# A change to a kernel

A Trainium2 kernel in raw Bass. Each change is traced through the code before it is run; then its result is given, and at the end why.

## The inputs

From the reference program:

~~~python
D_MODEL = 1024
BATCH = 1
SEQ = 256
DEPTH = 1
CHUNK = 64
Q_BLOCK = 128
SB_HEADS = 8
SB_HEAD_DIM = 64
DA_HEADS = 4
DA_HEAD_DIM = 64
SB_WIDTH = SB_HEADS * SB_HEAD_DIM
DA_WIDTH = DA_HEADS * 2 * DA_HEAD_DIM
IN_WIDTH = 3 * SB_WIDTH + 3 * DA_WIDTH
N_BRANCH = 2
ROPE_THETA = 500000.0
ROPE_DIM = DA_HEAD_DIM // 4
D_FF = ((8 * D_MODEL // 3 + 255) // 256) * 256
EPS = 1e-6
NEG_INF = -1e30
DEPTH_2 = 2
N_A = DEPTH_2 // 2
N_B = DEPTH_2 - N_A
RMS_EPS = 1e-6
FOX_HEADS = 16
FOX_HEAD_DIM = D_MODEL // FOX_HEADS
FOX_WIDTH = FOX_HEADS * FOX_HEAD_DIM
MLA_HEADS = 16
MLA_NOPE = 64
MLA_ROPE = 32
MLA_V = 64
KV_RANK = 4 * MLA_V
Q_RANK = 12 * MLA_V
ROPE_THETA_2 = 10000.0
D_FF_2 = ((8 * D_MODEL // 3 + 255) // 256) * 256
_drawn_inputs = setup_inputs
def setup_inputs(seed=0):
    out = dict(first_inputs(seed))
    for name, value in second_inputs(seed + 1).items():
        if name != "x":
            out[name + "_2"] = value
    return out
def setup_inputs(seed=0):
    import zlib
    import numpy as np
    out = dict(_drawn_inputs(seed))
    spreads = {}
    factors = {'g_q': 4.433,
     'g_k': 5.702,
     'lam_q1': 8.0,
     'lam_k2': 2.751,
     'g_sub': 4.644,
     'b_gate': 8.0,
     'g_ffn': 3.568,
     'attn_norm_2': 6.24,
     'ffn_norm_2': 3.477,
     'kv_norm_2': 8.0,
     'ckv_norm_2': 8.0,
     'cq_norm_2': 8.0,
     'final_norm_2': 2.785}
    for name, (base, spread) in spreads.items():
        noise = np.random.default_rng([zlib.crc32(name.encode()), seed]).standard_normal(out[name].shape)
        drawn = base * np.exp(spread * noise) if base else spread * noise
        out[name] = __import__('jax').numpy.asarray(drawn.astype(out[name].dtype))
    for name, factor in factors.items():
        out[name] = (out[name] * factor).astype(out[name].dtype)
    return out
~~~

## The kernel

This version passes the check below. Parts that the changes do not touch are left out, as marked.

~~~python
from contextlib import ExitStack
import numpy as np
import concourse.bass as bass
from concourse import mybir
P = 128
TOK = 256
D = 1024
NC = D // P
DFF = ((8 * D // 3 + 255) // 256) * 256
NG = DFF // 256
SLAB = 1024
SLOTS = 6
# ... lines 13 to 16 left out
NORMS = 7
# ... lines 18 to 20 left out
FOX = FFN1 + 6 * NG
FOXO = FOX + 24
FFN2 = FOXO + 8
DQ = FFN2 + 6 * NG
# ... lines 25 to 30 left out
NSLAB = FFN3 + 6 * NG
# ... lines 32 to 43 left out
C_ONES = 128
# ... lines 45 to 59 left out
def trunk(nc, xT_d, slab_d, vec_d, con_d, pos_d, out_d):
    f32, f32r, i32 = mybir.dt.float32, mybir.dt.float32r, mybir.dt.int32
    ALU, ACT = mybir.AluOpType, mybir.ActivationFunctionType
    with ExitStack() as ctx:
        def sb(name, shape, dt=f32):
            return ctx.enter_context(nc.sbuf_tensor(name, shape, dt))
        def sem(name):
            return ctx.enter_context(nc.semaphore(name))
# ... lines 68 to 70 left out
        xT = sb("xT", [P, NC, TOK])
# ... lines 72 to 77 left out
        rB = sb("rB", [P, TOK])
# ... lines 79 to 85 left out
        sumsq = sb("sumsq", [P, TOK])
# ... lines 87 to 108 left out
        low = chunks(arena, 9216, 4)
# ... lines 110 to 123 left out
        ones = span(con, C_ONES, P)
# ... lines 125 to 128 left out
        in_x = [sem(f"in_x{i}") for i in range(4)]
        in_vec, in_con, in_pos, out_done = (sem(n) for n in ("in_vec", "in_con", "in_pos", "out_done"))
        loaded = [sem(f"loaded{i}") for i in range(SLOTS)]
        hi_made, lo_made, slab_done = sem("hi_made"), sem("lo_made"), sem("slab_done")
        x_ready, ahi_ready, alo_ready = sem("x_ready"), sem("ahi_ready"), sem("alo_ready")
        bhi_ready, blo_ready = sem("bhi_ready"), sem("blo_ready")
        sum_done, r_ready, col_done, col_ready = sem("sum_done"), sem("r_ready"), sem("col_done"), sem("col_ready")
        qk_taken, v_taken = sem("qk_taken"), sem("v_taken")
        z_done, z_log, z_sp, z_masked, incl_done, a_exp, a_masked, sbo_done, sbo_hi, sbo_lo = (
            sem(n) for n in ("z_done", "z_log", "z_sp", "z_masked", "incl_done", "a_exp", "a_masked",
                             "sbo_done", "sbo_hi", "sbo_lo"))
        g_taken, g_scaled, g_ready, branch_taken = (sem(n) for n in ("g_taken", "g_scaled", "g_ready", "branch_taken"))
        pair_sq, pair_sum, pair_r, pair_n, rot_done, pair_ready = (
            sem(n) for n in ("pair_sq", "pair_sum", "pair_r", "pair_n", "rot_done", "pair_ready"))
        lam_ready, lamx_ready, lamc_ready = sem("lam_ready"), sem("lamx_ready"), sem("lamc_ready")
        ds_done, ds_taken, ds_exp, dp_ready, dt_done, dt_taken, do_done, do_taken, dms_done, dr_ready, \
            dn_ready, do_hi, do_lo = (
                sem(n) for n in ("ds_done", "ds_taken", "ds_exp", "dp_ready", "dt_done", "dt_taken", "do_done",
                                 "do_taken", "dms_done", "dr_ready", "dn_ready", "do_hi", "do_lo"))
        mix_ready, mhi_ready, mlo_ready = sem("mix_ready"), sem("mhi_ready"), sem("mlo_ready")
        acc_done = sem("acc_done")
        low_taken, gu_taken, gu_scaled, silu_ready, up_taken, ff_made, ffhi_ready, fflo_ready = (
            sem(n) for n in ("low_taken", "gu_taken", "gu_scaled", "silu_ready", "up_taken", "ff_made", "ffhi_ready",
                             "fflo_ready"))
        wf_ready, wfhi_ready, f_done, f_abs, f_log, f_ready, c_done, pick_ready, chi_ready, decay_ready = (
            sem(n) for n in ("wf_ready", "wfhi_ready", "f_done", "f_abs", "f_log", "f_ready", "c_done", "pick_ready",
                             "chi_ready", "decay_ready"))
        s_done, s_taken, p_exp, p_ready, t_done, t_taken, o_done, o_hi, o_lo = (
            sem(n) for n in ("s_done", "s_taken", "p_exp", "p_ready", "t_done", "t_taken", "o_done", "o_hi", "o_lo"))
        epsv_ready, latms_ready, lathi_ready, latlo_ready, latsum_done, latr_ready, latcol_done, latcol_ready = (
            sem(n) for n in ("epsv_ready", "latms_ready", "lathi_ready", "latlo_ready", "latsum_done", "latr_ready", "latcol_done",
                             "latcol_ready"))
        uq_taken, rq_ready, uk_taken, uv_taken, rope_ready, krope_ready = (
# ... lines 162 to 170 stand in the diff
            return 0.125 if g < HEADS else 96.0 ** -0.5
        def latent(i):
            if i < 6:
                return span(vec, V_CQ + i, 1), cq_hi[:, i, :], cq_lo[:, i, :]
            return span(vec, V_CKV + i - 6, 1), ckv_hi[:, i - 6, :], ckv_lo[:, i - 6, :]
        def lat_bank(i):
            return half((4, 0, 1, 2)[i % 4], 0)
        def gain(m, c):
            return span(vec, V_GAIN + 8 * m + c, 1)
        def half(b, i):
            return bank[b][:, i * TOK:(i + 1) * TOK]
        def acc(n):
            return half(n // 2, n % 2)
        QK_BANK, V_BANK = (4, 0, 1, 2), 3
        def qk_half(J, c):
            if J > 4 and c == 0:
                return half(2, 1)
            return half(QK_BANK[c], 0)
        def soft_bank(g):
            return bank[4 if g < HEADS and g % 2 else 6]
        GATE_BANK = (4, 2)
        def branch(s):
            return s % 4, s // 4
        def branch_bank(s):
            return 4 + s // 4 + 2 * (s % 2)
        def da_pair(p):
            return span(arena, (3072, 4096)[p % 2] + 2 * TOK * (p // 2), 2 * TOK)
        def kv_banks(e):
            return ((0, 1), (2, 3), (5, 6), (0, 1))[e]
        def uq_out(h):
            return half((4, 0, 1, 2)[h % 4], 0)
# ... lines 202 to 208 stand in the diff
            for n in range(SLOTS):
                sp.dma_start(stage[:, n, :], slab_d[n]).then_inc(loaded[n], 16)
                if n == 0:
                    sp.dma_start(vec[:, :], vec_d).then_inc(in_vec, 16)
                    for i in range(4):
                        sp.dma_start(xT[:, 2 * i:2 * i + 2, :], xT_d[:, 2 * i:2 * i + 2, :]).then_inc(in_x[i], 16)
                if n == 4:
                    sp.dma_start(con[:, :], con_d).then_inc(in_con, 16)
                    sp.dma_start(pos[:, :], pos_d).then_inc(in_pos, 16)
            def load(n, at):
                sp.wait_ge(lo_made, n + 1 - SLOTS)
                sp.dma_start(stage[:, n % SLOTS, :], slab_d[at]).then_inc(loaded[n % SLOTS], 16)
            def ffn_loads(base):
                for n in range(base, base + 5):
                    load(n, n)
                with sp.Fori(0, NG - 1) as i:
                    for c, shift in enumerate((1, 1, -2, 0, 0, 0)):
                        n = base + 5 + c
                        sp.wait_ge(lo_made, i * SLOTS + (n + 1 - SLOTS))
                        sp.dma_start(stage[:, n % SLOTS, :],
                                     slab_d[bass.ds(i * SLOTS + (n + shift), 1)].rearrange("a p n -> p (a n)")
                                     ).then_inc(loaded[n % SLOTS], 16)
                load(base + 6 * NG - 1, base + 6 * NG - 1)
            for n in range(SLOTS, FFN1):
                load(n, n)
            ffn_loads(FFN1)
            for n in range(FOX, FOXO):
                load(n, n + {1: 1, 2: -1}.get((n - FOX) % 6, 0))
            for n in range(FOXO, FFN2):
                load(n, n)
            ffn_loads(FFN2)
# ... lines 240 to 252 stand in the diff
                return nc.tensor.matmul(out, lhsT, rhs, start=start, stop=True, skip_group_check=True)
            def by_weights(slot, col, out, x_hi, x_lo, start):
                hi, lo = w_hi[:, slot, col:col + P], w_lo[:, slot, col:col + P]
                mm(out, hi, x_hi, start)
                mm(out, hi, x_lo, False)
                return mm(out, lo, x_hi, False)
            def by_tokens(hi, lo, out, x_hi, x_lo, start):
                mm(out, x_hi, hi, start)
                mm(out, x_lo, hi, False)
                return mm(out, x_hi, lo, False)
            def first_column_slabs(n, outs, m):
                pe.wait_ge(lo_made, n + len(outs))
                def product(i, k, low):
                    slot, w = (n + i) % SLOTS, slice(k * P, k * P + P)
                    if low:
                        return mm(outs[i], w_hi[:, slot, w], a_lo[:, k, :], False)
# ... lines 269 to 288 left out
            def row_slab(n, slot, x_hi, x_lo, first, free={}):
                pe.wait_ge(lo_made, n + 1)
                for c in range(NC):
                    if c in free:
                        pe.wait_ge(*free[c])
                    last = by_weights(slot, c * P, acc(c), x_hi, x_lo, first and c % 2 == 0)
                last.then_inc(slab_done, 1)
            def last_rows(n, xs, hi_ready, lo_ready, head=4):
# ... lines 297 to 303 left out
                for c in range(head):
                    by_weights(s0, c * P, acc(c), *xs[0], False)
                pe.wait_ge(*hi_ready[1])
                pe.wait_ge(lo_made, n + 2)
                for c in range(head):
                    mm(acc(c), w_hi[:, s1, c * P:c * P + P], x_hi, False)
                    mm(acc(c), w_lo[:, s1, c * P:c * P + P], x_hi, False)
                pe.wait_ge(*lo_ready[1])
                for c in range(head):
                    ended(c, mm(acc(c), w_hi[:, s1, c * P:c * P + P], x_lo, False))
                for c in range(head, NC):
                    for j, slot in enumerate((s0, s1)):
                        last = by_weights(slot, c * P, acc(c), *xs[j], False)
# ... lines 317 to 319 left out
            def norm_sum(m):
                pe.wait_ge(in_con, 16)
                pe.wait_ge(sq_added, add_index(m) + 7)
                mm(half(7, 0), ones, sumsq[:, :], True).then_inc(sum_done, 1)
# ... lines 324 to 418 left out
            def da_out_sum(h):
                pe.wait_ge(do_taken, h + 1)
                mm(half(1, 0), ones, sq[:, 0:TOK], True).then_inc(dms_done, 1)
            TILES = ((slice(0, 128), slice(0, P), slice(0, P)), (slice(128, 384), slice(P, TOK), slice(0, TOK)))
            def fox_scores(k):
# ... lines 424 to 431 left out
                for out, of_q, of_k in TILES:
                    for b, g, r in heads:
                        r = slice(r.start, r.start + 48)
                        last = mm(b[:, out], pick[r, g:g + 1].to_broadcast([48, P]), decay[r, of_k], False)
# ... lines 436 to 488 left out
            def ffn_round(f, base, i, last=False):
                n, q = base - 1 + 6 * i, 22 * f + 2 * i
                slot = [(base - 1 + c) % SLOTS for c in range(6)]
                for p in range(2):
                    pe.wait_ge(gu_taken, q + p - 1)
                    wide_slab(n + 3 * p, slot[3 * p], bank[4 + 2 * p])
                    pe.wait_ge(ff_made, q + p - 1)
# ... lines 496 to 508 left out
            def ffn(f, base):
                q = 22 * f
                if f:
                    pe.wait_ge(ff_made, q)
# ... lines 513 to 515 left out
                pe.wait_ge(r_ready, 2 * f + 2)
# ... lines 517 to 519 left out
                with pe.Fori(1, NG - 1) as i:
                    ffn_round(f, base, i)
                ffn_round(f, base, NG - 1, last=True)
# ... lines 523 to 530 left out
            for J in range(2):
                for c in range(6):
# ... lines 533 to 536 left out
                    if n == 4:
                        norm_cols(rB, r_ready, 1, bank[7][:, 256:258], col_done)
# ... lines 539 to 576 left out
            for J in range(4, 8):
                for c in range(6):
# ... lines 579 to 582 left out
                    if n == FOX + 2:
                        norm_cols(rB, r_ready, 3, bank[7][:, 256:258], col_done)
# ... lines 585 to 605 left out
            for i in range(9):
# ... lines 607 to 617 left out
                if i == 6:
                    pe.wait_ge(sq_added, add_index(5) - 1)
                    pe.wait_ge(epsv_ready, 1)
                    mm(half(7, 0), ones, sumsq[:, :], True).then_inc(latsum_done, 1)
            pe.wait_ge(latlo_ready, 8)
            for e in range(4):
                m, banks = UK + e, kv_banks(e)
                pe.wait_ge(lo_made, m + 1)
                if e == 2:
                    pe.wait_ge(ff_made, 22 * 2)
# ... lines 628 to 639 left out
                if e == 0:
                    pe.wait_ge(sq_added, add_index(5))
                    pe.wait_ge(latr_ready, 1)
                    mm(half(7, 0), ones, sumsq[:, :], True).then_inc(latsum_done, 1)
# ... lines 644 to 646 left out
                n = UQ + s
                if s == 0:
                    pe.wait_ge(rope_ready, 1)
                pe.wait_ge(lo_made, n + 1)
                for j in range(8):
                    h, b = divmod(8 * s + j, 6)
                    if b == 0 and h == 1:
                        pe.wait_ge(uv_taken, 2)
                    if b == 0 and h == 3:
                        pe.wait_ge(uk_taken, 2)
                    if b == 0 and h >= 4:
                        pe.wait_ge(uq_taken, h - 3)
                    last = by_weights(n % SLOTS, j * P, uq_out(h), cq_hi[:, b, :], cq_lo[:, b, :],
                                      b == 0)
                last.then_inc(slab_done, 1)
                attend(n)
# ... lines 663 to 673 stand in the diff
            steps = [0]
            def chain(ins):
                steps[0] += 1
                ins.then_inc(act_step, 1)
                act.wait_ge(act_step, steps[0])
            def split_hi(n, slot, turn):
                act.wait_ge(loaded[slot], 16 * (turn + 1))
                nc.scalar.activation(w_hi[:, slot, :], stage[:, slot, :], ACT.Copy).then_inc(hi_made, 1)
            def next_hi(n):
                if n + SLOTS < NSLAB:
                    act.wait_ge(slab_done, n + 1)
                    split_hi(n + SLOTS, n % SLOTS, n // SLOTS + 1)
            def inverse_rms(out, sums, count):
                chain(nc.scalar.activation(out, sums, ACT.Ln, scale=1.0 / count, bias=eps[0:out.shape[0], :]))
                return nc.scalar.activation(out, out, ACT.Exp, scale=-0.5)
            def inverse_root(t):
                chain(nc.scalar.activation(t, t, ACT.Ln))
                return nc.scalar.activation(t, t, ACT.Exp, scale=-0.5)
            def log1p_exp(t, sign=1.0):
                chain(nc.scalar.activation(t, t, ACT.Exp, scale=sign))
                return nc.scalar.activation(t, t, ACT.Ln, bias=1.0)
            def square(x, index):
                if index >= 2:
                    act.wait_ge(sq_added, index - 1)
                nc.scalar.activation(sq[:, (index % 2) * TOK:(index % 2 + 1) * TOK], x, ACT.Square
                                     ).then_inc(sq_made, 1)
            def squares(m, chunks_):
                for c in chunks_:
                    if c == 0:
                        nc.scalar.activation(sumsq[:, :], xT[:, c, :], ACT.Square).then_inc(sq_first, 1)
                    else:
                        square(xT[:, c, :], add_index(m) + c - 1)
            def norm_start(m):
                for c in range(NC):
                    act.wait_ge(x_ready, 8 * (m - 1) + c + 1)
                    nc.scalar.activation(a_hi[:, c, :], xT[:, c, :], ACT.Copy, scale=gain(m, c)
                                         ).then_inc(ahi_ready, 1)
                    squares(m, (c,))
            def norm_end(m):
                act.wait_ge(sum_done, m + 1)
                inverse_rms(rB[:, :], half(7, 0), D).then_inc(r_ready, 1)
            def v_out(J, v, n):
# ... lines 716 to 718 left out
                for t in range(2):
                    last = nc.scalar.activation(v[:, t, j * TOK:(j + 1) * TOK], half(V_BANK, t), ACT.Copy,
                                                scale=r_col[:, t:t + 1])
                last.then_inc(v_taken, 1)
            def latent_split(i):
# ... lines 724 to 727 left out
                if i in (0, 6):
                    nc.scalar.activation(sumsq[:, :], raw, ACT.Square).then_inc(sq_first, 1)
                else:
                    square(raw, add_index(5) - 6 + (i - 1 if i < 6 else 5))
                nc.scalar.activation(hi, raw, ACT.Copy, scale=g).then_inc(lathi_ready, 1)
# ... lines 733 to 742 left out
            def sb_out(c):
                act.wait_ge(sbo_done, 2 * c + 2)
                nc.scalar.activation(oa_hi[:, c, :], half(5, 0), ACT.Copy).then_inc(sbo_hi, 1)
            def da_exp(h):
                act.wait_ge(ds_taken, h + 1)
                for e in range(2):
                    for t, cols in enumerate((slice(0, 128), slice(128, 384))):
                        i = 2 * e + t
                        last = nc.scalar.activation(soft_p[:, e, cols], soft_s[:, e, cols], ACT.Exp, scale=0.125,
                                                    bias=s_neg[:, i:i + 1], accum_out=s_sum[:, i:i + 1])
                last.then_inc(ds_exp, 1)
            def da_turned(h):
                act.wait_ge(dt_done, h + 1)
                nc.scalar.activation(soft_t[:, h % 2, :], bank[0][:, 0:384], ACT.Copy).then_inc(dt_taken, 1)
            def da_squares(h):
                act.wait_ge(do_done, h + 1)
                nc.scalar.activation(o_raw[:, h % 2, :], half(5, 0), ACT.Copy)
                nc.scalar.activation(sq[:, 0:TOK], half(5, 0), ACT.Square).then_inc(do_taken, 1)
# ... lines 761 to 763 left out
            def da_out(h):
                act.wait_ge(dn_ready, h + 1)
                nc.scalar.activation(ob_hi[:, h, :], tmp[:, 5, :], ACT.Copy).then_inc(do_hi, 1)
            def exps(g):
                act.wait_ge(s_taken, g + 1)
                for t, cols in enumerate((slice(0, 128), slice(128, 384))):
                    i = 2 * (g % 2) + t
                    last = nc.scalar.activation(soft_p[:, g % 2, cols], soft_s[:, g % 2, cols], ACT.Exp,
                                                scale=soft_scale(g), bias=s_neg[:, i:i + 1],
                                                accum_out=s_sum[:, i:i + 1])
                last.then_inc(p_exp, 1)
            def turned(g):
                act.wait_ge(t_done, g + 1)
                nc.scalar.activation(soft_t[:, g % 2, :], bank[7][:, 0:384], ACT.Copy).then_inc(t_taken, 1)
            def out_hi(k):
                act.wait_ge(o_done, 2 * k + 2)
                nc.scalar.activation((fo_hi if k < 8 else mo_hi)[:, k % 8, :], half(5, 0), ACT.Copy).then_inc(o_hi, 1)
# ... lines 781 to 808 left out
            def ff_high(q, p):
                act.wait_ge(ff_made, q + 1)
                nc.scalar.activation(ff_hi[:, p, :], tmp[:, 4 + p, :], ACT.Copy).then_inc(ffhi_ready, 1)
            def low_out(n, i):
                act.wait_ge(slab_done, n + 1)
                nc.scalar.activation(low[:, i, :], half(4 + (0, 2, 1, 3)[i], 1), ACT.Copy).then_inc(low_taken, 1)
            def ffn_first(f, base):
                q = 22 * f
                for c in range(5):
                    n = base + c
                    if c == 1:
                        norm_end(2 * f + 1)
# ... lines 821 to 836 left out
            def ffn_round(f, base, i, last=False):
                for c in range(5 if last else 6):
# ... lines 839 to 849 left out
                    if not last or n + SLOTS < NSLAB:
                        act.wait_ge(slab_done, n + 1)
                        split_hi(n + SLOTS, slot, i + (base - 1 + c) // SLOTS + 1)
            def ffn(f, base):
                ffn_first(f, base)
                with act.Fori(1, NG - 1) as i:
                    ffn_round(f, base, i)
                ffn_round(f, base, NG - 1, last=True)
                nc.scalar.preload_act_table_set("natural_log_exp_and_others")
            def after_rows(base, m):
                norm_start(m)
# ... lines 861 to 865 left out
            for c in range(NC):
                if c % 2 == 0:
                    act.wait_ge(in_x[c // 2], 16)
                nc.scalar.activation(a_hi[:, c, :], xT[:, c, :], ACT.Copy, scale=gain(0, c)).then_inc(ahi_ready, 1)
# ... lines 870 to 872 left out
            nc.scalar.activation(wf_hi, wf, ACT.Copy).then_inc(wfhi_ready, 1)
            for n in range(DA):
                if n == 0:
                    act.wait_ge(in_con, 16)
                    norm_end(0)
# ... lines 878 to 888 left out
            def gates_out(c):
# ... lines 890 to 892 left out
                nc.scalar.activation(x, x, ACT.Exp, scale=-1.0).then_inc(g_ready, 2)
            for c in range(16):
# ... lines 895 to 901 left out
                if c < 4:
                    act.wait_ge(qk_taken, 12 if c < 2 else 16)
                    nc.scalar.activation(sq[:, :], da_pair(c), ACT.Square).then_inc(pair_sq, 1)
# ... lines 905 to 909 left out
            for s in range(8):
# ... lines 911 to 913 left out
                if side:
                    act.wait_ge(mix_ready, j + 1)
                    nc.scalar.activation(b_hi[:, 2 * j:2 * j + 2, :], gates[:, 2 * j:2 * j + 2, :], ACT.Copy
# ... lines 917 to 920 left out
            after_ffn = [FFN1 + 6 * NG - 2, FFN2 + 6 * NG - 2]
            norm_start(2)
            next_hi(after_ffn[0])
            next_hi(after_ffn[0] + 1)
            for n in range(FOX, FOXO):
                if n == FOX + 1:
                    norm_end(2)
# ... lines 928 to 933 left out
                if n == FOX + 5:
                    act.wait_ge(c_done, 1)
                    act.wait_ge(pick_ready, 4)
                    for r in (0, 64):
                        last = nc.scalar.activation(decay[r:r + 16, :], bank[7][r:r + 16, 256:512], ACT.Copy)
# ... lines 939 to 943 left out
            norm_start(4)
            next_hi(after_ffn[1])
            next_hi(after_ffn[1] + 1)
            for i in range(9):
                n = DQ + i
                if i < 4:
                    for c in (2 * i, 2 * i + 1):
                        nc.scalar.activation(b_hi[:, c, :], xT[:, c, :], ACT.Copy, scale=gain(7, c)
                                             ).then_inc(bhi_ready, 1)
                if i == 1:
                    norm_end(4)
# ... lines 955 to 962 left out
            def rope_keys():
                act.wait_ge(rope_ready, 1)
                for r in (64, 96):
                    nc.scalar.dma_start(mla_k[r:r + 32, :, :],
                                        k_rope[64:96, :].unsqueeze(1).to_broadcast([32, HEADS, TOK])
                                        ).then_inc(krope_ready, 16)
            for e in range(4):
                if e == 1:
                    act.wait_ge(latms_ready, 2)
                    inverse_root(rKV[:, :]).then_inc(latr_ready, 1)
                if e >= 2:
                    act.wait_ge(slab_done, UK + e + 1)
                    act.wait_ge(latcol_ready, 1)
                    for t in range(2):
                        last = nc.scalar.activation(mla_v[:, t, 512 * (e - 2):512 * (e - 1)],
                                                    bank[kv_banks(e)[t]][:, :], ACT.Copy, scale=r_col[:, t:t + 1])
                    last.then_inc(uv_taken, 1)
                next_hi(UK + e)
                if e == 1:
                    rope_keys()
            for s in range(12):
                next_hi(UQ + s)
                attend(UQ + s)
            rows_out(MLAO)
            after_rows(MLAO, 5)
# ... lines 988 to 998 stand in the diff
            def chain(ins):
                steps[0] += 1
                ins.then_inc(dve_step, 1)
                dve.wait_ge(dve_step, steps[0])
            def times(out, a, b):
                return nc.vector.tensor_tensor(out, a, b, ALU.mult)
            def minus_abs(out, x):
                return nc.vector.scalar_tensor_tensor(out, x, -1.0, x, ALU.mult, ALU.min)
            def minus_hi(out, a, hi):
                return nc.vector.tensor_tensor(out, a, hi.bitcast(f32), ALU.subtract)
            def split_lo(n, slot):
                dve.wait_ge(hi_made, n + 1)
                minus_hi(w_lo[:, slot, :], stage[:, slot, :], w_hi[:, slot, :]).then_inc(lo_made, 1)
            def next_lo(n):
                if n + SLOTS - LAG < NSLAB:
                    split_lo(n + SLOTS - LAG, (n - LAG) % SLOTS)
            def scaled_lo(out, x, g, hi):
                return nc.vector.scalar_tensor_tensor(out, x, g, hi.bitcast(f32), ALU.mult, ALU.subtract)
            def acc_ready(m, c, last_slab):
                if c < NC - 2:
# ... lines 1019 to 1036 stand in the diff
            def qk_out(J, c, n):
                q, k = ((sb_q, sb_k), (da_q, da_k), (fox_q, fox_k), (fox_q, fox_k))[J // 2]
                of, i = divmod(c, 2) if J < 4 else (c % 2, c // 2)
                chunk = 2 * (J % 2 if J < 4 else J - 4) + i
                src = qk_half(J, c)
                dve.wait_ge(slab_done, n + 1)
                dve.wait_ge(r_ready, 1 if J < 4 else 3)
                if c < 2 and J < 2:
                    nc.vector.scalar_tensor_tensor(q[:, chunk, :], src, 0.125, rB[:, :], ALU.mult, ALU.mult
                                                   ).then_inc(qk_taken, 1)
                else:
                    times((q, k)[of][:, chunk, :], src, rB[:, :]).then_inc(qk_taken, 1)
            def sb_softplus(c):
                for e in range(2):
                    dve.wait_ge(z_log, 2 * c + e + 1)
                    nc.vector.scalar_tensor_tensor(soft_p[:, e, :], bank[6 + e][:, 0:384], 0.0,
                                                   soft_s[:, e, :], ALU.max, ALU.add).then_inc(z_sp, 1)
# ... lines 1054 to 1056 left out
            def masked_max(i, b, mask, s, cols):
                return nc.vector.tensor_tensor_reduce(
                    out=s[:, cols], in0=b[:, cols], in1=con[:, mask + cols.start:mask + cols.stop], scale=1.0,
                    scalar=-3.0e38, op0=ALU.add, op1=ALU.max, accum_out=s_max[:, i:i + 1])
            TILES = (slice(0, 128), slice(128, 384))
            def da_max(h):
# ... lines 1063 to 1069 left out
                nc.vector.tensor_scalar(s_neg[:, 0:4], s_max[:, 0:4], -0.125, None, ALU.mult).then_inc(ds_taken, 1)
            def da_probs(h):
                dve.wait_ge(ds_exp, h + 1)
                chain(nc.vector.reciprocal(s_inv[:, 0:4], s_sum[:, 0:4]))
                nc.vector.tensor_scalar(s_inv[:, 4:6], s_inv[:, 2:4], neg_lam, None, ALU.mult)
                for t, cols in enumerate(TILES):
                    last = nc.vector.tensor_scalar(soft_p[:, 0, cols], soft_p[:, 0, cols], s_inv[:, t:t + 1], None,
                                                   ALU.mult)
                chain(last)
                for t, cols in enumerate(TILES):
                    last = nc.vector.scalar_tensor_tensor(soft_p[:, 0, cols], soft_p[:, 1, cols],
                                                          s_inv[:, 4 + t:5 + t], soft_p[:, 0, cols], ALU.mult,
                                                          ALU.add)
                last.then_inc(dp_ready, 1)
            def da_out(h):
# ... lines 1085 to 1087 left out
                nc.vector.scalar_tensor_tensor(tmp[:, 5, :], o_raw[:, h % 2, :], g_sub, tmp[:, 4, :], ALU.mult, ALU.mult
# ... lines 1089 to 1092 left out
            def maxima(g):
# ... lines 1094 to 1100 left out
                nc.vector.tensor_scalar(s_neg[:, i:i + 2], s_max[:, i:i + 2], -soft_scale(g), None, ALU.mult
                                        ).then_inc(s_taken, 1)
            def probs(g):
# ... lines 1104 to 1106 left out
                for t, cols in enumerate(TILES):
                    last = nc.vector.tensor_scalar(soft_p[:, g % 2, cols], soft_p[:, g % 2, cols],
                                                   s_inv[:, i + t:i + t + 1], None, ALU.mult)
# ... lines 1110 to 1136 left out
            def rows_out(base):
                for n in range(base, base + NC + 2):
                    attend_first(n)
                    if n < base + NC - 2:
                        next_lo(n)
                    attend(n)
            def after_rows(base, m):
                norm_start(m, base + NC - 1)
                next_lo(base + NC - 2)
                next_lo(base + NC - 1)
            def both_halves(out, b, i, count):
                dve.wait_ge(low_taken, count)
                return nc.vector.tensor_tensor(out, half(b, 0), low[:, i, :], ALU.add)
            def gate(q, p, lows):
                both_halves(tmp[:, p, :], 4 + 2 * p, p, lows + 1).then_inc(gu_taken, 1)
                dve.wait_ge(gu_taken, q + 1)
                times(tmp[:, p, :], tmp[:, p, :], rB[:, :]).then_inc(gu_scaled, 1)
            def plain_gate(n, q):
                dve.wait_ge(slab_done, n + 1)
                times(tmp[:, 0, :], half(4, 0), rB[:, :]).then_inc(gu_taken, 1)
            def silu_out(q, p):
                dve.wait_ge(silu_ready, q + 1)
                times(tmp[:, p, :], tmp[:, 2 + p, :], rB[:, :]).then_inc(silu_scaled, 1)
            def up(q, p, lows, ups):
# ... lines 1161 to 1163 left out
                times(tmp[:, 4 + p, :], tmp[:, 4 + p, :], tmp[:, p, :]).then_inc(ff_made, 1)
            def plain_up(n, q, p):
                dve.wait_ge(slab_done, n + 1)
                dve.wait_ge(silu_scaled, q + 1)
                nc.vector.tensor_tensor(tmp[:, 4 + p, :], half(5 + 2 * p, 0), tmp[:, p, :], ALU.mult
                                        ).then_inc(ff_made, 1)
# ... lines 1170 to 1172 left out
            def ffn_first(f, base):
                split_lo(base + 4, (base + 4) % SLOTS)
                split_lo(base + 5, (base + 5) % SLOTS)
                dve.wait_ge(r_ready, 2 * f + 2)
# ... lines 1177 to 1181 left out
                next_lo(base + 2)
                gate(q + 1, 1, lows)
                next_lo(base + 3)
                silu_out(q + 1, 1)
                up(q + 1, 1, lows, 20 * f)
                next_lo(base + 4)
                ff_low(q + 1, 1)
            def ffn_round(f, base, i, last=False):
                def round_lo(c):
                    n = base - 1 + 6 * i + c
                    if not last or n + SLOTS - LAG < NSLAB:
                        split_lo(n + SLOTS - LAG, (base - 1 + c - LAG) % SLOTS)
                for p in range(2):
                    q, lows = 22 * f + 2 * i + p, 41 * f + 4 * i + 2 * p - 2
                    gate(q, p, lows)
                    round_lo(3 * p)
                    silu_out(q, p)
                    if last and p:
                        plain_up(base + 63, q, 1)
                        ff_low(q, p)
                        round_lo(4)
                        return
                    round_lo(3 * p + 1)
                    up(q, p, lows, q - 2 * f - 1)
                    round_lo(3 * p + 2)
                    ff_low(q, p)
            def ffn(f, base):
                ffn_first(f, base)
# ... lines 1210 to 1218 stand in the diff
            for n in range(1, SLOTS - LAG):
                split_lo(n, n)
            for e in range(2):
                q, k = (span(vec, V_LAM + 128 * e + 64 * i, 64) for i in range(2))
                last = nc.vector.tensor_tensor_reduce(out=forget[:, 0:64] if e else tmp[:, 0, 0:64], in0=q, in1=k, scale=1.0,
                                                      scalar=0.0, op0=ALU.mult, op1=ALU.add,
                                                      accum_out=lam_sum[:, e:e + 1])
            last.then_inc(lam_ready, 1)
            nc.vector.tensor_scalar(g_sub, span(vec, V_GSUB, 1), 1.0 - LAMBDA_INIT, None, ALU.mult)
            for n in range(DA):
                if n == 2:
                    for c in range(4):
                        qk_out(0, c, c)
                next_lo(n)
                if n == 3:
                    column(0, 1)
# ... lines 1235 to 1238 left out
            for n in range(DA, GATE):
                attend_first(n)
                if n == DA:
                    dve.wait_ge(lamx_ready, 1)
                    chain(nc.vector.tensor_tensor(neg_lam, lam_exp[:, 1:2], lam_exp[:, 0:1], ALU.subtract))
                    chain(nc.vector.tensor_scalar(neg_lam, neg_lam, -LAMBDA_INIT, None, ALU.add))
                next_lo(n)
# ... lines 1246 to 1248 left out
            def normed_pair(p):
                x = da_pair(p)
                dve.wait_ge(pair_r, p + 1)
                nc.vector.scalar_tensor_tensor(x, x, span(vec, V_GQ + p % 2, 1),
                                               tmp[:, 4:6, :].rearrange("p c t -> p (c t)"), ALU.mult, ALU.mult
                                               ).then_inc(pair_n, 1)
            def rotated_pair(p):
                x, r = da_pair(p), tmp[:, 0:2, :]
                dve.wait_ge(rot_done, p + 1)
                for i in range(2):
                    t = slice(i * TOK, (i + 1) * TOK)
                    times(r[:, i, :], half(3, i), con[:, C_SIN:C_SIN + TOK])
                    last = times(x[:, t], x[:, t], con[:, C_COS:C_COS + TOK])
                chain(last)
                nc.vector.tensor_tensor(x, x, r.rearrange("p c t -> p (c t)"), ALU.add).then_inc(pair_ready, 1)
            for c in range(16):
                n = GATE + c
                attend_first(n)
                next_lo(n)
# ... lines 1268 to 1272 left out
                times(gates[:, c, :], half(GATE_BANK[c % 2], 0), rB[:, :]).then_inc(g_taken, 1)
                dve.wait_ge(g_taken, c + 1)
                nc.vector.tensor_scalar(gates[:, c, :], gates[:, c, :], span(vec, V_BGATE + c, 1), -87.0, ALU.add,
# ... lines 1276 to 1281 left out
            for s in range(8):
                n, (j, side) = BRANCH + s, branch(s)
                attend_first(n)
                next_lo(n)
# ... lines 1286 to 1290 left out
                times(gated, bank[branch_bank(s)][:, :].rearrange("p (c t) -> p c t", t=TOK), gated
                      ).then_inc(branch_taken, 1)
                if side:
                    dve.wait_ge(branch_taken, s + 1)
                    nc.vector.tensor_tensor(gates[:, 2 * j:2 * j + 2, :], gates[:, 2 * j:2 * j + 2, :], gated, ALU.add
# ... lines 1296 to 1302 left out
            chain(nc.vector.tensor_scalar(ang, arg, con[r, C_COLS + 1:C_COLS + 2], None, ALU.mult))
            chain(nc.vector.tensor_scalar(turns, ang, 0.15915494309189535, 12582912.0, ALU.mult, ALU.add))
            chain(nc.vector.tensor_scalar(turns, turns, -12582912.0, None, ALU.add))
            for part in TWO_PI:
                chain(nc.vector.scalar_tensor_tensor(ang, turns, -part, ang, ALU.mult, ALU.add))
            chain(nc.vector.tensor_scalar(arg, ang, 3.1415925, -3.1415925, ALU.min, ALU.max))
            chain(minus_abs(arg[0:32, :], ang[0:32, :]))
            nc.vector.tensor_scalar(arg[0:32, :], arg[0:32, :], 1.5707964, None, ALU.add).then_inc(trig_arg, 1)
# ... lines 1311 to 1313 left out
            for n in range(FOX, FOXO):
                attend_first(n)
                J, c = 4 + (n - FOX) // 6, (n - FOX) % 6
                if n == FOX + 1:
                    dve.wait_ge(trig_ready, 1)
                    nc.vector.tensor_scalar(trig[r, :], trig[r, :], con[r, C_COLS + 2:C_COLS + 3], None, ALU.mult
# ... lines 1320 to 1324 left out
                next_lo(n)
                if n >= FOX + 2 and c < 4:
                    qk_out(J, c, n)
                if n == FOX + 4:
                    dve.wait_ge(f_done, 1)
                    dve.wait_ge(col_ready, 2)
                    for part in range(2):
                        for t in range(2):
                            out = forget[:, 16 * t:16 * t + 16]
                            last = nc.vector.scalar_tensor_tensor(
                                out, bank[7][:, 32 * t + 16 * part:32 * t + 16 * part + 16], r_col[:, t:t + 1],
                                out if part else span(vec, V_BF, 16), ALU.mult, ALU.add)
# ... lines 1337 to 1350 left out
            def key_value_low(c):
                dve.wait_ge(bhi_ready, c + 1)
                scaled_lo(b_lo[:, c, :], xT[:, c, :], gain(7, c), b_hi[:, c, :]).then_inc(blo_ready, 1)
            def mean_square(out, count):
                nc.vector.scalar_tensor_tensor(out, half(7, 0), 1.0 / count, eps_v, ALU.mult, ALU.add
                                               ).then_inc(latms_ready, 1)
            for i in range(9):
                n = DQ + i
                next_lo(n)
                for c in {1: (0, 1), 2: (2, 3), 3: (4,), 4: (5,), 5: (6, 7)}.get(i, ()):
                    key_value_low(c)
                if i == 2:
                    dve.wait_ge(sum_done, 5)
                    nc.vector.tensor_scalar(eps_v, half(7, 0), EPS / D, EPS * EPS, ALU.mult, ALU.add
# ... lines 1365 to 1373 left out
                if i == 8:
                    b = lat_bank(8)
                    dve.wait_ge(slab_done, n + 1)
                    dve.wait_ge(r_ready, 5)
                    times(k_rope[64:96, :], b[64:96, :], trig[64:96, :])
                    chain(times(tmp[64:96, 0, :], b[96:128, :], trig[96:128, :]))
                    chain(nc.vector.tensor_tensor(k_rope[64:96, :], k_rope[64:96, :], tmp[64:96, 0, :], ALU.add))
                    times(k_rope[64:96, :], k_rope[64:96, :], rB[64:96, :]).then_inc(rope_ready, 1)
                    dve.wait_ge(latr_ready, 1)
                    dve.wait_ge(trig_signed, 1)
                    times(rQ[64:128, :], rQ[64:128, :], trig[64:128, :]).then_inc(rq_ready, 1)
                    dve.wait_ge(rq_ready, 1)
            for e in range(4):
                next_lo(UK + e)
# ... lines 1388 to 1391 left out
                if e in (1, 2):
                    dve.wait_ge(slab_done, UK + e)
                    for c in (0, 2):
                        src = bank[kv_banks(e - 1)[c // 2]]
                        for a in (0, 64):
                            h = 8 * (e - 1) + 2 * c + a // 64
                            last = times(mla_k[0:64, h:h + 3:2, :],
                                         src[a:a + 64, :].rearrange("p (c t) -> p c t", t=TOK),
                                         rKV[a:a + 64, :].unsqueeze(1).to_broadcast([64, 2, TOK]))
                    last.then_inc(uk_taken, 1)
                if e == 1:
                    dve.wait_ge(latcol_done, 1)
                    nc.vector.tensor_copy(r_col[:, :], bank[7][:, 256:258]).then_inc(latcol_ready, 1)
            for s in range(12):
                n = UQ + s
                attend_first(n)
                if s < 11:
                    next_lo(n)
                dve.wait_ge(slab_done, n + 1)
                for h in range(8 * s // 6, 8 * (s + 1) // 6):
                    if h == HEADS - 1:
                        dve.wait_ge(krope_ready, 32)
                    times(mla_q[:, h, :], uq_out(h), rQ[:, :]).then_inc(uq_taken, 1)
                if s == 11:
                    next_lo(n)
                attend(n)
# ... lines 1418 to 1429 stand in the diff
                t = t.rearrange("p (b t) -> p b t", b=3)[:, 0:3:2, :]
                return nc.gpsimd.affine_select(out=t, in_=t, compare_op=ALU.is_gt, fill=0.0, base=0,
                                               pattern=[[0, 2], [1, P]], channel_multiplier=-1)
            def add_squares(start, count, first):
                pool.wait_ge(sq_first, first)
                for i in range(start, start + count):
                    pool.wait_ge(sq_made, i + 1)
                    if i:
                        pool.wait_ge(sq_added, i)
                    nc.gpsimd.tensor_tensor(sumsq[:, :], sumsq[:, :], sq[:, (i % 2) * TOK:(i % 2 + 1) * TOK],
                                            ALU.add).then_inc(sq_added, 1)
            add_squares(0, 7, 1)
            for c in range(4):
                for e in range(2):
                    pool.wait_ge(z_sp, 2 * c + e + 1)
                    below(soft_p[:, e, :]).then_inc(z_masked, 1)
                for e in range(2):
                    pool.wait_ge(a_exp, 2 * c + e + 1)
                    below(soft_t[:, e, :]).then_inc(a_masked, 1)
            for m in range(1, 5):
                add_squares(add_index(m), 7, m + 1)
                if m == 1:
                    pool.wait_ge(slab_done, WOUT + NC)
                    nc.gpsimd.memset(decay[:, :].bitcast(f32), 0.0)
                    nc.gpsimd.memset(pick[:, :].bitcast(f32), 0.0).then_inc(pick_clear, 1)
                    pool.wait_ge(pick_clear, 1)
                    for a in range(0, P, 32):
                        nc.gpsimd.tensor_copy(pick[a:a + 16, :], ident[a:a + 16, a:a + 16]).then_inc(pick_ready, 1)
                        pool.wait_ge(pick_ready, a // 32 + 1)
# ... lines 1459 to 1468 stand in the diff
    con[:, C_ID:C_ID + P] = p == f
    con[:, C_ONES:C_ONES + P] = 1
    con[:, C_PAIR:C_PAIR + P] = p // 64 == f // 64
    half = ROPE_DIM // 2
    for m in range(P):
        if m % 64 < half:
            con[m + half, C_ROT + m] = -1
        elif m % 64 < ROPE_DIM:
            con[m - half, C_ROT + m] = 1
    con[:, C_TRI:C_TRI + P] = -1.0 * (p >= f)
    con[:, C_NEG:C_NEG + P] = -1
    con[:, C_TRIF:C_TRIF + P] = -8.0 * (p <= f)
    con[:, C_TRIF + P:C_TRIF + TOK] = -8
    for at, seen in ((C_MCHUNK, f // 64 <= p // 64), (C_MCAUSAL, f <= p)):
        for b in (0, 2):
            con[:, at + b * P:at + (b + 1) * P] = np.where(seen, 0, -1e30)
# ... lines 1485 to 1496 left out
def _slabs(a):
# ... lines 1498 to 1507 left out
    def ffn(gate, up, down):
        for i in range(NG):
# ... lines 1510 to 1568 left out
~~~

## The check

Each version is built for the chip and then run in the instruction-level simulator with its race detector on. The run must end, and the outputs must be finite and agree with the reference within bounds. A version can fail by a data race, a semaphore race, a deadlock, NaN or inf, wrong values, a read of memory that it has not written, or a refusal by the build. The simulator fills memory that was never written with NaN and refuses most reads of bytes that still belong to an earlier tile.

## Change 1, to the kernel above

~~~diff
--- before.py
+++ after.py
@@ -162,9 +162,10 @@
             sem(n) for n in ("uq_taken", "rq_ready", "uk_taken", "uv_taken", "rope_ready", "krope_ready"))
         fin_made = sem("fin_made")
         trig_arg, trig_ready = sem("trig_arg"), sem("trig_ready")
-        out_ready, pout_ready, fin_squared = sem("out_ready"), sem("pout_ready"), sem("fin_squared")
+        out_ready, fin_squared = sem("out_ready"), sem("fin_squared")
         sq_made, sq_added, sq_first = sem("sq_made"), sem("sq_added"), sem("sq_first")
         silu_scaled, trig_signed = sem("silu_scaled"), sem("trig_signed")
+        fin_added = sem("fin_added")
         pick_clear = sem("pick_clear")
         dve_step, act_step = sem("dve_step"), sem("act_step")
         def soft_scale(g):
@@ -202,7 +203,6 @@
         def add_index(m):
             return 7 * m + (6 if m > 4 else 0)
         outT, gained, squared = chunks(arena, 0, 8), chunks(arena, 2048, 8), chunks(arena, 4096, 8)
-        POOL_CHUNKS = (5, 7)
         block = ctx.enter_context(nc.Block())
         @block.sync
         def _(sp):
@@ -240,13 +240,12 @@
             for n in range(FFN2 + 6 * NG, FFN3):
                 load(n, n)
             ffn_loads(FFN3)
-            for c in range(NC):
-                if c in POOL_CHUNKS:
-                    sp.wait_ge(pout_ready, POOL_CHUNKS.index(c) + 1)
-                else:
-                    sp.wait_ge(out_ready, c + 1 - sum(p < c for p in POOL_CHUNKS))
-                sp.dma_start(out_d[:, c, :], outT[:, c, :]).then_inc(out_done, 16)
-            sp.wait_ge(out_done, 16 * NC)
+            for c in (0, 2, 4):
+                sp.wait_ge(out_ready, c // 2 + 1)
+                sp.dma_start(out_d[:, c:c + 2, :], outT[:, c:c + 2, :]).then_inc(out_done, 16)
+            sp.wait_ge(out_ready, 4)
+            sp.dma_start(out_d[:, 6, :], outT[:, 6, :]).then_inc(out_done, 16)
+            sp.wait_ge(out_done, 16 * 5)
         @block.tensor
         def _(pe):
             def mm(out, lhsT, rhs, start):
@@ -663,11 +662,12 @@
             rows_out(MLAO, lambda c: (mo_hi[:, c, :], mo_lo[:, c, :]), lambda c: (o_hi, 8 + c + 1),
                      lambda c: (o_lo, 8 + c + 1), free={0: (uq_taken, 14), 2: (uq_taken, 15), 4: (uq_taken, 16)})
             ffn(2, FFN3)
-            for c in range(NC):
+            pe.wait_ge(ff_made, 22 * 3)
+            pe.wait_ge(fin_added, 4)
+            mm(half(7, 0), ones, sumsq[:, :], True)
+            for c in (5, 6, 7):
                 pe.wait_ge(fin_squared, c + 1)
-                if c == 0:
-                    pe.wait_ge(ff_made, 22 * 3)
-                last = mm(half(7, 0), ones, squared[:, c, :], c == 0)
+                last = mm(half(7, 0), ones, squared[:, c, :], False)
             last.then_inc(sum_done, 1)
         @block.scalar
         def _(act):
@@ -988,11 +988,15 @@
             ffn(2, FFN3)
             for c in range(NC):
                 act.wait_ge(x_ready, 8 * 5 + c + 1)
-                nc.scalar.activation(squared[:, c, :], xT[:, c, :], ACT.Square).then_inc(fin_squared, 1)
-            for c in range(NC):
-                nc.scalar.activation(gained[:, c, :], xT[:, c, :], ACT.Copy, scale=gain(6, c)).then_inc(fin_made, 1)
-                if c == 1:
-                    norm_end(6)
+                nc.scalar.activation(squared[:, c, :] if c else sumsq[:, :], xT[:, c, :], ACT.Square
+                                     ).then_inc(fin_squared, 1)
+                if c == 3:
+                    for i in range(2):
+                        nc.scalar.activation(gained[:, i, :], xT[:, i, :], ACT.Copy, scale=gain(6, i)
+                                             ).then_inc(fin_made, 1)
+            norm_end(6)
+            act.wait_ge(out_ready, 4)
+            nc.scalar.dma_start(out_d[:, NC - 1, :], outT[:, NC - 1, :]).then_inc(out_done, 16)
         @block.vector
         def _(dve):
             steps = [0]
@@ -1019,18 +1023,19 @@
                     dve.wait_ge(acc_done, 3 * (m - 1) + c // 2 + 1)
                 else:
                     dve.wait_ge(slab_done, last_slab + 1)
+            def residual(m, c, last_slab):
+                acc_ready(m, c, last_slab)
+                nc.vector.tensor_tensor(xT[:, c, :], xT[:, c, :], acc(c), ALU.add).then_inc(x_ready, 1)
             def norm_start(m, last_slab):
                 def low(c):
                     dve.wait_ge(ahi_ready, 8 * m + c + 1)
                     scaled_lo(a_lo[:, c, :], xT[:, c, :], gain(m, c), a_hi[:, c, :]).then_inc(alo_ready, 1)
                 for c in range(NC):
                     if m:
-                        acc_ready(m, c, last_slab)
-                        nc.vector.tensor_tensor(xT[:, c, :], xT[:, c, :], acc(c), ALU.add).then_inc(x_ready, 1)
-                    if c and m < NORMS - 1:
+                        residual(m, c, last_slab)
+                    if c:
                         low(c - 1)
-                if m < NORMS - 1:
-                    low(NC - 1)
+                low(NC - 1)
             def column(m, count):
                 dve.wait_ge(col_done, count)
                 nc.vector.tensor_copy(r_col[:, :], bank[7][:, 256:258]).then_inc(col_ready, 1)
@@ -1210,9 +1215,10 @@
                 with dve.Fori(1, NG - 1) as i:
                     ffn_round(f, base, i)
                 ffn_round(f, base, NG - 1, last=True)
-                norm_start(2 * f + 2, base + 6 * NG - 1)
-                next_lo(base + 6 * NG - 2)
-                next_lo(base + 6 * NG - 1)
+                if f < 2:
+                    norm_start(2 * f + 2, base + 6 * NG - 1)
+                    next_lo(base + 6 * NG - 2)
+                    next_lo(base + 6 * NG - 1)
             split_lo(0, 0)
             dve.wait_ge(in_vec, 16)
             norm_start(0, None)
@@ -1418,12 +1424,24 @@
             rows_out(MLAO)
             after_rows(MLAO, 5)
             ffn(2, FFN3)
+            def add_square(c):
+                dve.wait_ge(fin_squared, c + 1)
+                if c > 1:
+                    dve.wait_ge(fin_added, c - 1)
+                nc.vector.tensor_tensor(sumsq[:, :], sumsq[:, :], squared[:, c, :], ALU.add).then_inc(fin_added, 1)
+            for c in range(NC):
+                residual(6, c, NSLAB - 1)
+                if c == 5:
+                    for i in (1, 2, 3, 4):
+                        add_square(i)
+            for c in range(2, NC):
+                dve.wait_ge(x_ready, 8 * 5 + c + 1)
+                nc.vector.tensor_scalar(gained[:, c, :], xT[:, c, :], gain(6, c), None, ALU.mult).then_inc(fin_made, 1)
+            dve.wait_ge(fin_made, NC)
             dve.wait_ge(r_ready, 7)
-            for c in range(NC):
-                if c in POOL_CHUNKS:
-                    continue
-                dve.wait_ge(fin_made, c + 1)
-                times(outT[:, c, :], gained[:, c, :], rB[:, :]).then_inc(out_ready, 1)
+            for c in range(0, NC, 2):
+                times(outT[:, c:c + 2, :], gained[:, c:c + 2, :], rB[:, :].unsqueeze(1).to_broadcast([P, 2, TOK])
+                      ).then_inc(out_ready, 1)
         @block.gpsimd
         def _(pool):
             def below(t):
@@ -1459,10 +1477,6 @@
             add_squares(add_index(5) - 6, 5, 6)
             add_squares(add_index(5) - 1, 1, 7)
             add_squares(add_index(5), 7, 8)
-            pool.wait_ge(r_ready, 7)
-            for c in POOL_CHUNKS:
-                pool.wait_ge(fin_made, c + 1)
-                nc.gpsimd.tensor_tensor(outT[:, c, :], gained[:, c, :], rB[:, :], ALU.mult).then_inc(pout_ready, 1)
 def _constants():
     con = np.zeros((P, C_END), np.float32)
     p, f = np.arange(P)[:, None], np.arange(P)[None, :]
~~~

### Trace

1. The hunks in order.
 - Semaphores: `pout_ready` goes and `fin_added` comes, so the count is level.
 - `POOL_CHUNKS` is removed.
 - SP: three two-chunk stores (0-1, 2-3, 4-5), one store of chunk 6, and a final wait of 80 on `out_done`.
 - PE: four matmuls into `half(7, 0)` instead of eight, from `sumsq` and `squared` 5, 6, 7.
 - ACT: square 0 goes to `sumsq`, `gained` 0 and 1 are made at c == 3, then `norm_end(6)`, then a DMA of chunk 7.
 - DVE helpers: `residual` is split out of `norm_start`, which now always calls `low`.
 - DVE ffn: the tail runs only for f < 2.
 - DVE end: eight residuals, four adds into `sumsq`, `gained` 2..7, four double-width products.
 - Pool: its two output products go.

2. Does `x_ready` keep its numbering? `norm_start` runs for m = 1..5 (`after_rows` for 1, 3, 5; ffn f = 0, 1 for 2, 4), giving 40. `residual(6, c, NSLAB - 1)` gives 41..48. ACT waits `8 * 5 + c + 1`, which is 41..48. They match. `base + 6 * NG - 1` with base FFN3 is NSLAB-1, so the PSUM waits are the former ones: `acc_done` 16, 16, 17, 17, 18, 18, then `slab_done` NSLAB.

3. Are weight splits lost by skipping `next_lo` for f = 2? The value of LAG is not printed. `ffn_first` opens with `split_lo(base + 4...)` and `split_lo(base + 5...)`, and later calls `next_lo(base + 2)`, which must make base+6; that gives LAG = 2. The skipped calls have n+4 = NSLAB+2 and NSLAB+3, which the guard `n + SLOTS - LAG < NSLAB` turned into nothing. Nothing is lost. Norm 6 never ran `low` before, and norms 0..5 always did, so the simplified condition is equivalent.

4. Who writes `sumsq`, and after whom? Pool's last adds are `add_squares(add_index(5), 7, 8)`. PE's `norm_sum(5)` waits for them and increments `sum_done` to 6, and ACT's `norm_end(5)` waits for 6. ACT's square 0 for the final norm comes later on ACT's own queue, so both Pool's writes and PE's read lie behind it. `sq_first` totals 6 norms plus 2 latent firsts, 8, so Pool never waits for a new increment.

5. The DVE adds. `add_square(1)` waits `fin_squared` 2, which covers ACT's write of `sumsq` and of `squared[:, 1, :]`, then raises `fin_added` to 1. `add_square(2)` waits `fin_squared` 3 and `fin_added` 1; number 4 waits 5 and 3, and ends at 4. The Trainium skill's VectorE page warns that the drain does not make a same-engine read after write safe; `dve.wait_ge(fin_added, c - 1)` supplies the wait at each step.

6. Can these block? The adds sit after residual 5, so `x_ready` is 46. ACT needs 45 for its fifth square and waits on nothing else between squares; `gained` 0 and 1 have no wait of their own. DVE proceeds to residuals 6 and 7, which need only PE's last slab. PE ends `ffn(2, FFN3)` without any final-norm semaphore. No cycle forms here.

7. The PE sum. `pe.wait_ge(ff_made, 22 * 3)` stays ahead of the first write of bank 7, so `plain_up`'s reads there are done. `fin_added` 4 means `sumsq` holds chunks 0..4. The first matmul has start True, which clears the bank's bits; the three others add. Waits are 6, 7, 8 on `fin_squared`. Chunks 0..4 plus 5, 6, 7 make all eight, each once. The increment on the last makes `sum_done` 7, and `norm_end(6)` waits m+1 = 7. `ones` was multiplied with both `sumsq` and `squared` before, so operand types are not new.

8. Overwriting `rB`: ACT's Ln writes it after `sum_done` 7. DVE's last ffn reads precede its x_ready increments, for which ACT waited. The only later readers are the final products behind `r_ready` 7.

9. `gained`. ACT writes 0 and 1 after `x_ready` 44; DVE writes 2..7, each behind its own `x_ready` wait (43 up to 48), which also makes its residual visible. The regions are disjoint: chunks of 256 columns from 2048, with outT at 0 and squared at 4096, and `low` from 9216. Could arena 2048..2559 still be read by the last ffn slab when ACT writes it earlier than before? The arena layout is mostly left out; the ffn lines printed use `tmp`, `ff_hi` and `low`, and `squared` was already written at this point. No printed line shows a conflict.

10. `fin_made` takes increments from two engines: 2 from ACT and 6 from DVE. The only wait is `dve.wait_ge(fin_made, NC)`, 8, the total. No subset can meet it, so every `gained` chunk is complete. No intermediate threshold remains.

11. The products. `gained[:, c:c + 2, :]` is [128, 2, 256], and `rB[:, :].unsqueeze(1).to_broadcast([P, 2, TOK])` has the same shape; the form is used already with `rKV`. All is in SBUF, starting at partition 0. `tensor_scalar` with a [P, 1] gain and None follows `neg_lam`'s form. `out_ready` goes 1..4 for c = 0, 2, 4, 6.

12. Stores. SP waits 1, 2, 3 for chunk pairs, then 4 for chunk 6. ACT waits 4 and sends chunk 7. Chunks 0..7 are covered once. `out_done` receives 5 × 16 = 80. Two queues feed one semaphore; the DMA page warns that partial counts can be filled by another DMA, but 80 is the full total, so it is reached only when all five have landed. SP's final wait covers ACT's DMA too.

13. Removed waits: SP's on `pout_ready` and Pool's on `r_ready` and `fin_made` protected only Pool's products, which are gone. No printed line uses the deleted names.

14. The riskiest new access is the DVE accumulation into `sumsq` that ACT starts and PE reads. It is closed by `dve.wait_ge(fin_squared, c + 1)`, the `fin_added` chain and `pe.wait_ge(fin_added, 4)`. The residual doubt is the unseen arena layout and how a checker treats `fin_made` and `out_done` with two sources. The forecast is that the version should pass.

Verdict before the run: it passes the check (chance of passing: 86 in 100).

### Result

The version passed the check.

## Why change 1 passed

A near version failed with a data race:

~~~text
RaceCondition: Single-core race (core 0)
READ(xT) without proper synchronization with prior op WRITE(xT) which is DVE instruction #1339, but this READ is only synchronized with DVE instructions through #1337.
Prior Instruction I-9026 : DVE TensorTensor wait:S[slab_done]>=319 out=[dt.float32@xT_set+1536:[[2048, 128], [1, 256]]] in=[dt.float32@xT_set+1536:[[2048, 128], [1, 256]], dt.float32@bank3_set:[[512, 128], [1, 256]]] op=AluOpType.add  update:S[x_ready]++1
[cut]
~~~

From that version to this one:

~~~diff
--- before.py
+++ after.py
@@ -1436,4 +1436,5 @@
                         add_square(i)
             for c in range(2, NC):
+                dve.wait_ge(x_ready, 8 * 5 + c + 1)
                 nc.vector.tensor_scalar(gained[:, c, :], xT[:, c, :], gain(6, c), None, ALU.mult).then_inc(fin_made, 1)
             dve.wait_ge(fin_made, NC)
~~~

The tightest place is the DVE's own read of `xT`. One loop ends with `residual(6, c, NSLAB - 1)` for chunks 6 and 7, and the loop after it reads `xT[:, c, :]` into `gained` for chunks 2 to 7. `dve.wait_ge(x_ready, 8 * 5 + c + 1)` orders each read: it waits for 47 at chunk 6 and 48 at chunk 7, the values that those two residuals raise, and only the DVE raises `x_ready`.

The near version differs by that line alone. Its message names the prior write at `xT_set+1536`, which is 6 × 256, so chunk 6, and bank 3. The reader's line is cut; it is likely the `tensor_scalar` of chunk 6. The reader was covered only through #1337. That is likely the third `add_square`, whose completion `dve.wait_ge(fin_added, c - 1)` awaits before the fourth; residual 6 is #1339. Chunks 2 to 5 were written before the adds, which explains why chunk 6 is blamed first.

The deciding rule is the checker's, from the message: DVE queue order does not synchronise a read with an earlier DVE write. The Trainium skill's VectorE page also says that the drain does not make a same-engine read-after-write safe. It adds that one intervening DVE op removed the measured staleness, and several stand between here. Harm on a chip from the near version is therefore unclear, and not run.

The trace in hindsight. The forecast was right. Step 9 decided it: `gained` 2..7 are made "each behind its own `x_ready` wait (43 up to 48), which also makes its residual visible". That is the very line the near version lacked, though step 14 ranked the `sumsq` accumulation as riskier. Step 3 inferred LAG from printed calls, since its value is left out, and step 9 left the arena layout open. The pass settles, for the simulator, the doubts of step 14: the arena overlap, and `fin_made` and `out_done` fed by two sources and awaited only at their totals, 8 and 80.

To carry over. When a consumer of a tensor moves onto the engine that writes it, check each chunk's read for a wait or an explicit drain that covers that write; chunks covered by other waits in between can hide the gap until the last ones.
